# A change to a kernel

A Trainium2 kernel in Tile for eight cores. Each change is traced through the code before it is run; then its result is given, and at the end why.

## The inputs

From the reference program:

~~~python
D_MODEL = 1024
BATCH = 1
SEQ = 512
DEPTH = 2
DEC_BATCH = 1
DEC_SEQ = 256
PAST_LEN = 128
N_META = 16
BLOCK = 128
WINDOW = 128
N_HEADS = 8
N_KV_HEADS = 2
GQA_GROUP = N_HEADS // N_KV_HEADS
HEAD_DIM = 64
Q_DIM = N_HEADS * HEAD_DIM
KV_DIM = N_KV_HEADS * HEAD_DIM
POOL_DIM = D_MODEL // 2
POOL_WINDOWS = (2, 4, 8, 16)
N_POOL_GROUPS = len(POOL_WINDOWS)
POOL_GROUP = POOL_DIM // N_POOL_GROUPS
IN_DIM = Q_DIM + 2 * KV_DIM + POOL_DIM
MIX_DIM = Q_DIM + POOL_DIM
N_FOURIER_GROUPS = 4
FOURIER_GROUP = D_MODEL // N_FOURIER_GROUPS
D_FF = 2816
N_EVEN = (DEPTH + 1) // 2
N_ODD = DEPTH // 2
EPS = 1e-6
NEG_INF = -1e30
kernel_name = "hybrid_bidir_swa_pool_fnet_encoder"
_drawn_inputs = setup_float32
def setup_float32(seed: int = 0) -> dict:
    key = jax.random.key(0)
    ks = jax.random.split(key, 20)
    f32 = jnp.float32
    def nrm(k, shape, scale):
        return jax.random.normal(k, shape, f32) * scale
    def gain(k, shape):
        return 1.0 + 0.02 * jax.random.normal(k, shape, f32)
    return {
        "x_prompt": nrm(ks[0], (BATCH, SEQ, D_MODEL), 1.0),
        "x_sample": nrm(ks[1], (DEC_BATCH, DEC_SEQ, D_MODEL), 1.0),
        "meta_tokens": nrm(ks[2], (N_META, D_MODEL), 1.0),
        "norm_ffn1": gain(ks[3], (DEPTH, D_MODEL)),
        "ffn1_w_gate": nrm(ks[4], (DEPTH, D_MODEL, D_FF), D_MODEL ** -0.5),
        "ffn1_w_up": nrm(ks[5], (DEPTH, D_MODEL, D_FF), D_MODEL ** -0.5),
        "ffn1_w_down": nrm(ks[6], (DEPTH, D_FF, D_MODEL), D_FF ** -0.5),
        "norm_mix": gain(ks[7], (DEPTH, D_MODEL)),
        "w_in_ap": nrm(ks[8], (N_EVEN, D_MODEL, IN_DIM), D_MODEL ** -0.5),
        "attn_sink": nrm(ks[9], (N_EVEN, N_HEADS), 0.5),
        "pool_w": nrm(ks[10], (N_EVEN, N_POOL_GROUPS, POOL_GROUP, POOL_GROUP), POOL_GROUP ** -0.5),
        "pool_scale": gain(ks[11], (N_EVEN, POOL_DIM)),
        "w_out_ap": nrm(ks[12], (N_EVEN, MIX_DIM, D_MODEL), MIX_DIM ** -0.5),
        "w_out_fourier": nrm(ks[13], (N_ODD, D_MODEL, D_MODEL), D_MODEL ** -0.5),
        "norm_ffn2": gain(ks[14], (DEPTH, D_MODEL)),
        "ffn2_w_gate": nrm(ks[15], (DEPTH, D_MODEL, D_FF), D_MODEL ** -0.5),
        "ffn2_w_up": nrm(ks[16], (DEPTH, D_MODEL, D_FF), D_MODEL ** -0.5),
        "ffn2_w_down": nrm(ks[17], (DEPTH, D_FF, D_MODEL), D_FF ** -0.5),
        "norm_final": gain(ks[18], (D_MODEL,)),
    }
def setup_float32(seed=0):
    import zlib
    import numpy as np
    out = dict(_drawn_inputs(seed))
    spreads = {}
    factors = {'norm_ffn1': 5.222,
     'norm_mix': 3.657,
     'attn_sink': 60.352,
     'pool_scale': 5.024,
     'norm_ffn2': 6.078,
     'norm_final': 8.391}
    for name, (base, spread) in spreads.items():
        noise = np.random.default_rng([zlib.crc32(name.encode()), seed]).standard_normal(out[name].shape)
        drawn = base * np.exp(spread * noise) if base else spread * noise
        out[name] = __import__('jax').numpy.asarray(drawn.astype(out[name].dtype))
    for name, factor in factors.items():
        out[name] = (out[name] * factor).astype(out[name].dtype)
    return out
def setup_inputs():
    return {k: jnp.asarray(v).astype(jnp.bfloat16) for k, v in setup_float32(0).items()}
~~~

## The kernel

This version passes the check below. Lines that stand in the diff are not repeated here, as marked.

~~~python
import math
import ml_dtypes
import numpy as np
import concourse.bass as bass
import concourse.tile as tile
from concourse import mybir
BF = mybir.dt.bfloat16
F32 = mybir.dt.float32
I32 = mybir.dt.int32
AF = mybir.ActivationFunctionType
ALU = mybir.AluOpType
ALL = ("core_a", "core_b", "hbm")
GROUPS = [list(range(8))]
EPS = 1e-6
D = 1024
FF = 352
MT = [(0, 128), (128, 128), (256, 96)]
CH = [
    dict(name="P1", seq=0, pos=0, T=256, tiles=[(0, 128), (128, 128)]),
    dict(name="P2", seq=0, pos=256, T=272, tiles=[(0, 128), (128, 128), (256, 16)]),
    dict(name="S", seq=1, pos=0, T=272, tiles=[(0, 128), (128, 128), (256, 16)]),
]
SEQS = [528, 272]
SEQ_TILES = [[(128 * i, min(128, L - 128 * i)) for i in range((L + 127) // 128)] for L in SEQS]
def input_shard_spec():
    return {
        "ffn1_w_gate": (None, None, ALL),
        "ffn1_w_up": (None, None, ALL),
        "ffn1_w_down": (None, ALL, None),
        "ffn2_w_gate": (None, None, ALL),
        "ffn2_w_up": (None, None, ALL),
        "ffn2_w_down": (None, ALL, None),
        "norm_mix": (None, ALL),
        "norm_ffn2": (None, ALL),
        "norm_final": (ALL,),
        "attn_sink": (None, ALL),
        "pool_w": (None, ("core_a", "core_b"), "hbm", None),
        "pool_scale": (None, ("core_a", "core_b")),
        "w_out_fourier": (None, None, ALL),
    }
def _bf(a):
    return np.ascontiguousarray(np.asarray(a, dtype=np.float64).astype(np.float32).astype(ml_dtypes.bfloat16))
def _dft(n, rows, cols, scale, fn):
    k = (np.outer(rows, cols) % n).astype(np.float64)
    return fn(2 * np.pi * k / n) * scale
# ... lines 46 to 57 stand in the diff
    c["dftf"] = _bf(np.stack([cf, sf]).transpose(2, 0, 1, 3))
    for s, L in enumerate(SEQS):
        nt = len(SEQ_TILES[s])
        t = np.zeros((128, nt, 2, L))
        for i, (o, n) in enumerate(SEQ_TILES[s]):
            t[:n, i, 0] = _dft(L, np.arange(o, o + n), np.arange(L), L ** -0.5, np.cos)
            t[:n, i, 1] = -_dft(L, np.arange(o, o + n), np.arange(L), L ** -0.5, np.sin)
        c["dftl%d" % s] = _bf(t)
    nt = sum(len(x) for x in SEQ_TILES)
    pb = np.zeros((8, 128, nt, 144))
    for r in range(8):
        w = (2, 4, 8, 16)[r // 2]
        j = 0
        for s, L in enumerate(SEQS):
            B = np.zeros((L, L))
            for t in range(L):
                lo, hi = max(t - w // 2, 0), min(t + w - w // 2, L)
                B[lo:hi, t] = 1.0 / (hi - lo)
                B[t, t] -= 1.0
            for o, n in SEQ_TILES[s]:
                for q in range(144):
                    t = o - 8 + q
                    if 0 <= t < L:
                        pb[r, :n, j, q] = B[o : o + n, t]
                j += 1
    c["poolb"] = _bf(pb)
    return c
def kernel(tc, ins, outs):
    nc = tc.nc
    cst = {k: nc.inline_tensor(v, name="kc_" + k) for k, v in _consts().items()}
    pools = []
    def pool(name, bufs, psum=False):
        cm = tc.psum_pool(name=name, bufs=bufs) if psum else tc.sbuf_pool(name=name, bufs=bufs)
        pools.append(cm)
        return cm.__enter__()
    P = pool("persist", 1)
    X = pool("xload", 3)
    W = pool("work", 3)
    W2 = pool("work2", 2)
# ... lines 97 to 104 stand in the diff
        t = P.tile(shape, dt, name=name, tag=tag, bufs=3) if tag else P.tile(shape, dt, name=name)
        dma(t[:], src, eng)
        return t
    def x_rows(ch, off, n):
        src = ins["x_prompt"] if ch["seq"] == 0 else ins["x_sample"]
        a = ch["pos"] + off
        parts = []
        if a < 16:
            parts.append((0, 16 - a, ins["meta_tokens"][a:16, :]))
            parts.append((16 - a, n - (16 - a), src[0, 0 : a + n - 16, :]))
        else:
            parts.append((0, n, src[0, a - 16 : a - 16 + n, :]))
        return parts
    xt = {}
    def load_x(ci):
# ... lines 120 to 126 stand in the diff
        k = (f, l)
        if which == "g":
            wg[k] = load("wg%d%d" % k, [128, 8, FF], BF, ins["ffn%d_w_gate" % f][l].rearrange("(k p) f -> p k f", p=128), tag="wg")
        elif which == "u":
            wu[k] = load("wu%d%d" % k, [128, 8, FF], BF, ins["ffn%d_w_up" % f][l].rearrange("(k p) f -> p k f", p=128), tag="wu")
        else:
            t = P.tile([128, 3, D], BF, name="wd%d%d" % k, tag="wd", bufs=3)
            src = ins["ffn%d_w_down" % f][l]
# ... lines 135 to 162 stand in the diff
    nc.vector.memset(ones8[:], 1.0 / D)
    hb = [P.tile([128, 8, c["T"]], BF, name="hb" + c["name"]) for c in CH]
    own = [P.tile([128, c["T"]], BF, name="own" + c["name"]) for c in CH]
    row = [P.tile([1, c["T"]], BF, name="row" + c["name"]) for c in CH]
    rows = [P.tile([8, c["T"]], BF, name="rows" + c["name"]) for c in CH]
    send = [P.tile([128, 8, c["T"]], BF, name="send" + c["name"]) for c in CH]
    recv = [P.tile([128, 8, c["T"]], BF, name="recv" + c["name"]) for c in CH]
    h = [P.tile([128, c["T"]], F32, name="h" + c["name"]) for c in CH]
    rbc = [None] * 3
    rtok = [None] * 3
    def newton(v, out, n, tag):
        sh = W2.tile([128, n], I32, name="nsh", tag="nsh" + tag)
        nc.vector.tensor_single_scalar(sh[:], v[:].bitcast(I32), 1, op=ALU.logical_shift_right)
        y = W2.tile([128, n], F32, name="ny", tag="ny" + tag)
        nc.vector.tensor_scalar(y[:].bitcast(I32), sh[:], -1.0, float(0x5F3759DF), op0=ALU.mult, op1=ALU.add)
        for it in range(2):
            a = W2.tile([128, n], F32, name="na", tag="na" + tag)
            nc.vector.tensor_tensor(a[:], y[:], y[:], op=ALU.mult)
            b = W2.tile([128, n], F32, name="nb", tag="nb" + tag)
            nc.vector.scalar_tensor_tensor(b[:], in0=a[:], scalar=-0.5, in1=v[:], op0=ALU.mult, op1=ALU.mult)
            if it == 1:
                y2 = out
            else:
                y2 = W2.tile([128, n], F32, name="ny2", tag="ny2" + tag)
# ... lines 187 to 216 stand in the diff
            cc.wait_inc(cc.sems[0], inc, acquire=[recv[ci][:]])
    def exchange_ag(ci):
        with tc.collective(replica_groups=GROUPS, shared_outs=[hb[ci][:], rows[ci][:]], sems=2, stream="c%d" % ci) as cc:
            inc = cc.remote_dma_broadcast_einops(hb[ci][:], own[ci][:], remote_sem=cc.sems[0], repeat="R p f -> S p R f")
# ... lines 221 to 305 stand in the diff
    w_loc = P.tile([128, D], BF, name="w_loc")
    w_pg = P.tile([128, D], BF, name="w_pg")
# ... lines 308 to 314 stand in the diff
    poolb = P.tile([128, 8, 144], BF, name="poolb")
    sbufs = [P.tile([128, 385], F32, name="s_%d" % i) for i in range(3)]
    def load_mixer():
        wi = ins["w_in_ap"][0]
        offs = [pid_s * 64, (pid_s // 4) * 64 + 512, (pid_s // 4) * 64 + 640, pid_s * 64 + 768]
        for q in range(4):
            dma(w_in[:, :, 64 * q : 64 * q + 64], wi[:, bass.ds(offs[q], 64)].rearrange("(k p) f -> p k f", p=128))
        wo = ins["w_out_ap"][0]
        dma(w_loc[0:64, :], wo[bass.ds(pid_s * 64, 64), :])
# ... lines 324 to 342 stand in the diff
            nc.scalar.copy(w_loc[64:128, 512 * hf : 512 * hf + 512], pw[64:128, :])
    qT = [P.tile([64, L], BF, name="qT%d" % s) for s, L in enumerate(SEQS)]
# ... lines 345 to 414 stand in the diff
        for m in range(8):
            pd = PD.tile([128, 512], F32, name="pso", tag="pd")
            nc.tensor.matmul(pd[:, :T], w_loc[:, 128 * m : 128 * m + 128], mixT[s][:, pos : pos + T], start=True, stop=True)
            if m % 2:
                nc.vector.tensor_copy(send[ci][:, m, :], pd[:, :T])
            else:
                nc.scalar.copy(send[ci][:, m, :], pd[:, :T])
        exchange_rs(ci)
    wf = P.tile([128, 8, 128], BF, name="wf")
    dftf = P.tile([128, 2, 2, 256], BF, name="dftf")
    dftl = [P.tile([128, len(SEQ_TILES[s]), 2, L], BF, name="dftl%d" % s) for s, L in enumerate(SEQS)]
    wcs = P.tile([128, 8, 256], BF, name="wcs")
    ftok = [[P.tile([128, 256], BF, name="ft%d_%d" % (s, i)) for i in range(len(SEQ_TILES[s]))] for s in range(2)]
    def load_fourier():
        dma(wf[:], ins["w_out_fourier"][0].rearrange("(k p) f -> p k f", p=128))
        dma(dftf[:], cst["dftf"][:, :, :, :])
        for s in range(2):
            dma(dftl[s][:], cst["dftl%d" % s][:, :, :, :])
    def prep_fourier():
        wv = wf[:].rearrange("p (g k) f -> p g k f", k=2)
        ov = wcs[:].rearrange("p (g m) f -> p g m f", m=2)
        for cs in range(2):
            for m in range(2):
                pw = PD.tile([128, 4, 128], F32, name="pwf", tag="pd")
                for k in range(2):
                    nc.tensor.matmul(pw[:], dftf[:, cs, k, 128 * m : 128 * m + 128], wv[:, :, k, :], start=k == 0, stop=k == 1)
                nc.scalar.copy(ov[:, :, m, 128 * cs : 128 * cs + 128], pw[:])
# ... lines 442 to 453 stand in the diff
        pf = PD.tile([128, 512], F32, name="pf2", tag="pd")
        nt = len(SEQ_TILES[s])
        for i, (o, n) in enumerate(SEQ_TILES[s]):
            for cs in range(2):
                nc.tensor.matmul(pf[:, :T], ftok[s][i][:n, 128 * cs : 128 * cs + 128], dftl[s][:n, i, cs, pos : pos + T], start=i == 0 and cs == 0, stop=i == nt - 1 and cs == 1)
# ... lines 459 to 532 stand in the diff
~~~

## The check

Each version is built for the chip and then run in the instruction-level simulator with its race detector on. The run must end, and the outputs must be finite and agree with the reference within bounds. A version can fail by a data race, a semaphore race, a deadlock, NaN or inf, wrong values, a read of memory that it has not written, or a refusal by the build. The simulator fills memory that was never written with NaN and refuses most reads of bytes that still belong to an earlier tile. Tile gives a tile its slot at its first write; tiles of one tag take their slots in the order in which the code first writes them, while other ready work may be reordered; a deadlock over slots is found when the kernel is built. The race detector takes semaphore waits and drains, with what follows from them, as order. Queue order serves between TensorE's matmuls and transposes, except in the row-tile case below; on another engine it does not order a compute instruction's write after an earlier compute instruction's read, whatever the distance. It also counts as data races, when nothing orders them, two engines on one PSUM bank and 32-partition quadrant, reads included; two matmuls from different row tiles of one tiling mode into one bank and quadrant; and two Pool instructions in which different Q7 cores both read or both write the same 16 partitions, the cores being counted from each operand's start partition. A wait on an engine's compute instruction covers its earlier compute instructions. Most reads of SBUF or PSUM bytes last written under another tensor's name are refused, padding included.

## Change 1, to the kernel above

~~~diff
--- before.py
+++ after.py
@@ -46,12 +46,11 @@
 def _consts():
     c = {}
     c["ident"] = _bf(np.eye(128))
-    c["ident32"] = np.eye(128, dtype=np.float32)
     p = np.arange(128)[:, None]
     col = np.arange(384)[None, :]
     dist = np.abs(p + 128 - col)
     c["ndist"] = _bf(np.where(dist <= 128, -dist.astype(np.float64), -1e36))
-    c["slopes"] = np.ascontiguousarray(np.tile((2.0 ** -(np.arange(8) + 1.0))[None, :], (128, 1)).astype(np.float32))
+    c["slopes"] = np.ascontiguousarray(np.tile((2.0 ** -(np.arange(8) + 1.0))[:, None, None], (1, 128, 1)).astype(np.float32))
     fr = np.arange(256)
     cf = _dft(256, fr, fr, 1.0 / 16.0, np.cos).reshape(2, 128, 256)
     sf = _dft(256, fr, fr, 1.0 / 16.0, np.sin).reshape(2, 128, 256)
@@ -97,8 +96,6 @@
     PG = pool("pg", 2, True)
     PD = pool("pd", 3, True)
     PM = pool("pm", 1, True)
-    pid_s = nc.sync.partition_id()
-    pid_v = nc.vector.partition_id()
     def dma(out, in_, eng=None):
         return (eng or nc.sync).dma_start(out=out, in_=in_)
     def load(name, shape, dt, src, eng=None, tag=None):
@@ -120,7 +117,7 @@
         for ti, (o, n) in enumerate(CH[ci]["tiles"]):
             t = X.tile([128, D], BF, name="xt", tag="xt", bufs=5)
             for p0, pn, src in x_rows(CH[ci], o, n):
-                dma(t[p0 : p0 + pn, :], src, nc.scalar)
+                dma(t[p0 : p0 + pn, :], src)
             xt[ci, ti] = t
     wg, wu, wd = {}, {}, {}
     def load_w(f, l, which):
@@ -135,28 +132,27 @@
             dma(t[:, 0:2, :], src[0:256, :].rearrange("(k p) f -> p k f", p=128))
             dma(t[0:96, 2, :], src[256:352, :])
             wd[k] = t
-    def column(name, src1d):
-        a = P.tile([128, 1], BF, name=name + "b")
-        dma(a[:], src1d.rearrange("(p o) -> p o", o=1), nc.gpsimd)
-        b = P.tile([128, 1], F32, name=name)
-        nc.gpsimd.tensor_copy(b[:], a[:])
-        return b
+    ident = P.tile([128, 128], BF, name="ident")
+    grow = P.tile([16, 128], BF, name="grow")
+    gcol = P.tile([128, 16], F32, name="gcol")
+    grow1 = P.tile([1, 128], BF, name="grow1")
+    gcol1 = P.tile([128, 1], F32, name="gcol1")
+    G_MIX, G_F2, G_FIN, G_PS = [8, 9], [10, 11], 12, 13
     load_x(0)
-    g0bc = P.tile([128, D], BF, name="g0bc")
-    dma(g0bc[:], ins["norm_ffn1"][0:1, :].broadcast_to([128, D]))
-    ident = load("ident", [128, 128], BF, cst["ident"][:, :])
+    dma(ident[:], cst["ident"][:, :])
+    nc.gpsimd.memset(grow[:], 0.0)
+    nc.gpsimd.dma_start(out=grow[0:8, :], in_=ins["norm_ffn1"][0].rearrange("(k p) -> k p", p=128))
+    nc.gpsimd.dma_start(out=grow[8:10, :], in_=ins["norm_mix"][:, :])
+    nc.gpsimd.dma_start(out=grow[10:12, :], in_=ins["norm_ffn2"][:, :])
+    nc.gpsimd.dma_start(out=grow[12:13, :], in_=ins["norm_final"][:].rearrange("(o p) -> o p", o=1))
+    nc.gpsimd.dma_start(out=grow[13:14, :], in_=ins["pool_scale"][:, :])
     load_w(1, 0, "g")
     load_w(1, 0, "u")
+    load_w(1, 0, "d")
     load_x(1)
     load_x(2)
-    load_w(1, 0, "d")
-    ident32 = load("ident32", [128, 128], F32, cst["ident32"][:, :])
-    g_mix = [column("gmix%d" % l, ins["norm_mix"][l, :]) for l in range(2)]
-    g_f2 = [column("gf2%d" % l, ins["norm_ffn2"][l, :]) for l in range(2)]
-    pid_g = nc.gpsimd.partition_id()
-    g_f1 = column("gf11", ins["norm_ffn1"][1, bass.ds(pid_g * 128, 128)])
-    g_fin = column("gfin", ins["norm_final"][:])
-    pscale = column("pscale", ins["pool_scale"][0, :])
+    pid_s = nc.sync.partition_id()
+    pid_p = nc.tensor.partition_id()
     ones = P.tile([128, 1], BF, name="ones")
     nc.vector.memset(ones[:], 1.0)
     ones8 = P.tile([8, 1], BF, name="ones8")
@@ -187,30 +183,46 @@
             nc.vector.scalar_tensor_tensor(y2[:], in0=b[:], scalar=1.5, in1=y[:], op0=ALU.add, op1=ALU.mult)
             y = y2
         return out
-    def prologue(ci):
-        ch = CH[ci]
+    def prep_gains():
+        ps = PM.tile([128, 16], BF, name="psg0", tag="pm")
+        nc.tensor.transpose(ps[:], grow[:], ident[:16, :16])
+        nc.vector.tensor_copy(gcol[:], ps[:])
+    def pro_stats(ci):
+        ch = CH[ci]
+        nt = len(ch["tiles"])
+        v = W.tile([128, 3], F32, name="v", tag="v")
+        nc.vector.memset(v[:], 1.0)
+        ss = W.tile([128, 3], F32, name="ss0", tag="ss0")
         for ti, (o, n) in enumerate(ch["tiles"]):
             x = xt[ci, ti]
-            ss = W.tile([128, 1], F32, name="ss0", tag="ss0")
-            junk = W2.tile([128, D], BF, name="junk", tag="junk", bufs=1)
-            nc.scalar.activation(junk[:n, :], x[:n, :], AF.Square, accum_out=ss[:n, :])
-            v = W.tile([128, 1], F32, name="v0", tag="v0")
-            if n < 128:
-                nc.vector.memset(v[:], 1.0)
-            nc.vector.tensor_scalar(v[:n, :], ss[:n, :], 1.0 / D, EPS, op0=ALU.mult, op1=ALU.add)
-            r = W.tile([128, 1], F32, name="r0", tag="r0")
-            newton(v, r, 1, "p")
-            xn = W2.tile([128, D], BF, name="xn", tag="xn")
-            nc.vector.scalar_tensor_tensor(xn[:n, :], in0=x[:n, :], scalar=r[:n, :], in1=g0bc[:n, :], op0=ALU.mult, op1=ALU.mult)
+            junk = W2.tile([128, D], BF, name="junk", tag="junk")
+            if ci == 0 and ti == 1:
+                nc.vector.tensor_tensor_reduce(junk[:n, :], x[:n, :], x[:n, :], 1.0, 0.0, ALU.mult, ALU.add, ss[:n, ti : ti + 1])
+            else:
+                nc.scalar.activation(junk[:n, :], x[:n, :], AF.Square, accum_out=ss[:n, ti : ti + 1])
+        full = sum(1 for _, n in ch["tiles"] if n == 128)
+        nc.vector.tensor_scalar(v[:, :full], ss[:, :full], 1.0 / D, EPS, op0=ALU.mult, op1=ALU.add)
+        if full < nt:
+            n = ch["tiles"][-1][1]
+            nc.vector.tensor_scalar(v[:n, full:nt], ss[:n, full:nt], 1.0 / D, EPS, op0=ALU.mult, op1=ALU.add)
+        finish_stats(ci, v)
+    def pro_transpose(ci):
+        ch = CH[ci]
+        for ti, (o, n) in enumerate(ch["tiles"]):
+            x = xt[ci, ti]
             ps = PD.tile([128, 8, 128], BF, name="pst", tag="pd")
             for k in range(8):
-                nc.tensor.transpose(ps[:, k, :n], xn[:n, 128 * k : 128 * k + 128], ident[:n, :n])
-            (nc.scalar.copy if ti % 2 else nc.vector.tensor_copy)(hb[ci][:, :, o : o + n], ps[:, :, :n])
-            xs = W.tile([128, 128], BF, name="xs", tag="xs")
-            nc.vector.tensor_copy(xs[:n, :], x[:n, bass.ds(pid_v * 128, 128)])
-            ps2 = PM.tile([128, 128], BF, name="pst2", tag="pm")
-            nc.tensor.transpose(ps2[:, :n], xs[:n, :], ident[:n, :n])
-            nc.scalar.copy(h[ci][:, o : o + n], ps2[:, :n])
+                nc.tensor.transpose(ps[:, k, :n], x[:n, 128 * k : 128 * k + 128], ident[:n, :n])
+            ka = 5
+            nc.vector.tensor_tensor(hb[ci][:, 0:ka, o : o + n], ps[:, 0:ka, :n], gcol[:, 0:ka].unsqueeze(2).broadcast_to([128, ka, n]), op=ALU.mult)
+            for k in range(ka, 8):
+                nc.scalar.activation(hb[ci][:, k, o : o + n], ps[:, k, :n], AF.Copy, scale=gcol[:, k : k + 1])
+    def pro_resid(ci):
+        ch = CH[ci]
+        ps2 = PM.tile([128, 512], BF, name="pst2", tag="pm")
+        for ti, (o, n) in enumerate(ch["tiles"]):
+            nc.tensor.transpose(ps2[:, o : o + n], xt[ci, ti][:n, bass.ds(pid_p * 128, 128)], ident[:n, :n])
+        nc.scalar.copy(h[ci][:], ps2[:, : ch["T"]])
     def exchange_rs(ci):
         with tc.collective(replica_groups=GROUPS, shared_outs=[recv[ci][:]], sems=1, stream="c%d" % ci) as cc:
             inc = cc.remote_dma_broadcast_einops(recv[ci][:], send[ci][:], remote_sem=cc.sems[0], rearrange="R p S f -> S p R f")
@@ -221,85 +233,118 @@
             inc2 = cc.remote_dma_broadcast_einops(rows[ci][:], row[ci][:], remote_sem=cc.sems[1], repeat="R p f -> S (R p) f")
             cc.wait_inc(cc.sems[0], inc, acquire=[hb[ci][:]])
             cc.wait_inc(cc.sems[1], inc2, acquire=[rows[ci][:]])
-    def publish(ci, gain):
+    def publish1(ci, gain):
         T = CH[ci]["T"]
-        nc.vector.tensor_scalar(own[ci][:], h[ci][:], gain[:], None, op0=ALU.mult)
         sq = W.tile([128, 272], BF, name="sq", tag="sq")
         nc.scalar.activation(sq[:, :T], h[ci][:], AF.Square)
+        nc.vector.tensor_scalar(own[ci][:], h[ci][:], gain, None, op0=ALU.mult)
+        return sq
+    def publish2(ci, sq):
+        T = CH[ci]["T"]
         ps = PM.tile([1, 512], F32, name="pss", tag="pm")
         nc.tensor.matmul(ps[:, :T], ones[:], sq[:, :T], start=True, stop=True)
         nc.scalar.copy(row[ci][:], ps[:, :T])
         exchange_ag(ci)
-    def norm_in(ci, need_bc=True):
+    def finish_stats(ci, v):
+        r = W.tile([128, 3], F32, name="rt", tag="rt%d" % ci, bufs=2)
+        newton(v, r, 3, "n")
+        rh = W.tile([128, 3], BF, name="rh", tag="rh%d" % ci, bufs=2)
+        nc.vector.tensor_copy(rh[:], r[:])
+        rl = W.tile([128, 3], BF, name="rl", tag="rl%d" % ci, bufs=2)
+        nc.vector.tensor_tensor(rl[:], r[:], rh[:], op=ALU.subtract)
+        rtok[ci] = (r, rh, rl)
+    def norm_stats(ci):
         ch = CH[ci]
         nt = len(ch["tiles"])
+        v = W.tile([128, 3], F32, name="v", tag="v")
+        nc.vector.memset(v[:], 1.0)
         ps = PM.tile([128, 4], F32, name="psr", tag="pm")
         for i, (o, n) in enumerate(ch["tiles"]):
             nc.tensor.matmul(ps[:n, i : i + 1], rows[ci][:, o : o + n], ones8[:], start=True, stop=True)
-        v = W.tile([128, 3], F32, name="v", tag="v")
-        if any(n < 128 for _, n in ch["tiles"]):
-            nc.vector.memset(v[:, nt - 1 : nt], 1.0)
-            nc.vector.tensor_scalar(v[:, : nt - 1], ps[:, : nt - 1], EPS, None, op0=ALU.add)
+        full = sum(1 for _, n in ch["tiles"] if n == 128)
+        nc.vector.tensor_scalar(v[:, :full], ps[:, :full], EPS, None, op0=ALU.add)
+        if full < nt:
             n = ch["tiles"][-1][1]
-            nc.vector.tensor_scalar(v[:n, nt - 1 : nt], ps[:n, nt - 1 : nt], EPS, None, op0=ALU.add)
-        else:
-            nc.vector.tensor_scalar(v[:, :nt], ps[:, :nt], EPS, None, op0=ALU.add)
-            if nt < 3:
-                nc.vector.memset(v[:, nt:], 1.0)
-        r = W.tile([128, 3], F32, name="rt", tag="rt%d" % ci, bufs=2)
-        newton(v, r, 3, "n")
-        rtok[ci] = r
-        if need_bc:
-            pb = PM.tile([128, 512], F32, name="prb", tag="pm")
-            for i, (o, n) in enumerate(ch["tiles"]):
-                nc.tensor.matmul(pb[:, o : o + n], r[:n, i : i + 1].broadcast_to([n, 128]), ident32[:n, :n], start=True, stop=True)
-            b = W.tile([128, 272], F32, name="rb", tag="rb%d" % ci, bufs=1)
-            nc.scalar.copy(b[:, : ch["T"]], pb[:, : ch["T"]])
-            rbc[ci] = b
-    def ffn(ci, f, l, first=False):
+            nc.vector.tensor_scalar(v[:n, full:nt], ps[:n, full:nt], EPS, None, op0=ALU.add)
+        finish_stats(ci, v)
+    def norm_bc(ci):
+        ch = CH[ci]
+        _, rh, rl = rtok[ci]
+        pb = PM.tile([128, 512], F32, name="prb", tag="pm")
+        for i, (o, n) in enumerate(ch["tiles"]):
+            for j, t in enumerate((rh, rl)):
+                nc.tensor.matmul(pb[:, o : o + n], t[:n, i : i + 1].broadcast_to([n, 128]), ident[:n, :n], start=j == 0, stop=j == 1)
+        b = W.tile([128, 272], F32, name="rb", tag="rb%d" % ci, bufs=1)
+        nc.scalar.copy(b[:, : ch["T"]], pb[:, : ch["T"]])
+        rbc[ci] = b
+    def ffn(ci, f, l, first=False, hooks={}):
         T = CH[ci]["T"]
         key = (f, l)
-        if not first:
-            norm_in(ci)
         act = W2.tile([128, 3, 272], BF, name="act", tag="act")
-        for mi, (m0, mn) in enumerate(MT):
-            pg = PG.tile([128, 512], F32, name="psg", tag="g")
+        pgs, pus = {}, {}
+        def hook(n):
+            for fn in hooks.get(n, ()):
+                fn()
+        def gate(mi):
+            m0, mn = MT[mi]
+            pgs[mi] = pg = PG.tile([128, 512], F32, name="psg", tag="g")
             for k in range(8):
                 nc.tensor.matmul(pg[:mn, :T], wg[key][:, k, m0 : m0 + mn], hb[ci][:, k, :], start=k == 0, stop=k == 7)
-            pu = PG.tile([128, 512], F32, name="psu", tag="u")
+        def up(mi):
+            m0, mn = MT[mi]
+            pus[mi] = pu = PG.tile([128, 512], F32, name="psu", tag="u")
             for k in range(8):
                 nc.tensor.matmul(pu[:mn, :T], wu[key][:, k, m0 : m0 + mn], hb[ci][:, k, :], start=k == 0, stop=k == 7)
+        def elem(mi):
+            m0, mn = MT[mi]
             s = W.tile([128, 272], F32, name="sg", tag="sg")
-            if first:
-                nc.scalar.activation(s[:mn, :T], pg[:mn, :T], AF.Silu)
-            else:
-                t = W.tile([128, 272], F32, name="tg", tag="tg")
-                nc.vector.tensor_tensor(t[:mn, :T], pg[:mn, :T], rbc[ci][:mn, :T], op=ALU.mult)
-                nc.scalar.activation(s[:mn, :T], t[:mn, :T], AF.Silu)
-            nc.vector.tensor_tensor(act[:mn, mi, :T], pu[:mn, :T], s[:mn, :T], op=ALU.mult)
+            t = W.tile([128, 272], F32, name="tg", tag="tg")
+            nc.vector.tensor_tensor(t[:mn, :T], pgs[mi][:mn, :T], rbc[ci][:mn, :T], op=ALU.mult)
+            nc.scalar.activation(s[:mn, :T], t[:mn, :T], AF.Silu)
+            nc.vector.tensor_tensor(act[:mn, mi, :T], pus[mi][:mn, :T], s[:mn, :T], op=ALU.mult)
+        gate(0)
+        if first:
+            gate(1)
+            norm_bc(ci)
+            up(0)
+            elem(0)
+        else:
+            norm_stats(ci)
+            up(0)
+            gate(1)
+            norm_bc(ci)
+            elem(0)
+        hook("m0")
+        up(1)
+        elem(1)
+        hook("m1")
+        gate(2)
+        up(2)
+        elem(2)
+        hook("m2")
         for m in range(8):
             pd = PD.tile([128, 512], F32, name="psd", tag="pd")
             for ki, (k0, kn) in enumerate(MT):
                 nc.tensor.matmul(pd[:, :T], wd[key][:kn, ki, 128 * m : 128 * m + 128], act[:kn, ki, :T], start=ki == 0, stop=ki == 2)
-            if m % 2:
+            if m in (4, 6, 7):
                 nc.vector.tensor_copy(send[ci][:, m, :], pd[:, :T])
             else:
                 nc.scalar.copy(send[ci][:, m, :], pd[:, :T])
+            hook("d%d" % m)
         exchange_rs(ci)
+        hook("end")
     def reduce_add(ci, kind):
         T = CH[ci]["T"]
-        a = W2.tile([128, 4, 272], BF, name="ra", tag="ra")
+        a = W2.tile([128, 4, 272], BF, name="ra", tag="ra", bufs=1)
         nc.vector.tensor_tensor(a[:, :, :T], recv[ci][:, 0:4, :], recv[ci][:, 4:8, :], op=ALU.add)
-        b = W2.tile([128, 2, 272], F32, name="rb2", tag="rb2")
+        b = W2.tile([128, 2, 272], F32, name="rb2", tag="rb2", bufs=1)
         nc.vector.tensor_tensor(b[:, :, :T], a[:, 0:2, :T], a[:, 2:4, :T], op=ALU.add)
-        c = W2.tile([128, 272], F32, name="rc", tag="rc")
+        c = W2.tile([128, 272], F32, name="rc", tag="rc", bufs=1)
         nc.vector.tensor_tensor(c[:, :T], b[:, 0, :T], b[:, 1, :T], op=ALU.add)
         if kind == "ffn":
-            d = W2.tile([128, 272], F32, name="rd", tag="rd")
+            d = W2.tile([128, 272], F32, name="rd", tag="rd", bufs=1)
             nc.vector.scalar_tensor_tensor(d[:, :T], in0=c[:, :T], scalar=0.5, in1=rbc[ci][:, :T], op0=ALU.mult, op1=ALU.mult)
             nc.vector.tensor_tensor(h[ci][:], h[ci][:], d[:, :T], op=ALU.add)
-        elif kind == "ffn0":
-            nc.vector.scalar_tensor_tensor(h[ci][:], in0=c[:, :T], scalar=0.5, in1=h[ci][:], op0=ALU.mult, op1=ALU.add)
         else:
             nc.vector.tensor_tensor(h[ci][:], h[ci][:], c[:, :T], op=ALU.add)
     w_in = P.tile([128, 8, 256], BF, name="w_in")
@@ -308,7 +353,6 @@
     wpl = P.tile([64, 128], BF, name="wpl")
     negd = P.tile([128, 384], BF, name="negd")
     bias = P.tile([128, 384], F32, name="abias")
-    slp = P.tile([128, 8], F32, name="slp")
     slp1 = P.tile([128, 1], F32, name="slp1")
     sinkb = P.tile([128, 1], BF, name="sinkb")
     sink = P.tile([128, 1], F32, name="sink")
@@ -324,19 +368,22 @@
         dma(w_pg[:], wo[bass.ds((pid_s // 2) * 128 + 512, 128), :])
         dma(wpl[:], ins["pool_w"][0, 0])
         dma(negd[:], cst["ndist"][:, :])
-        dma(slp[:], cst["slopes"][:, :])
+        dma(slp1[:], cst["slopes"][bass.ds(pid_s, 1), :, :].rearrange("o p q -> (o p) q"))
+        dma(grow1[:], ins["norm_ffn1"][1:2, bass.ds(pid_s * 128, 128)])
         dma(sinkb[:], ins["attn_sink"][0:1, 0:1].broadcast_to([128, 1]))
         dma(poolb[:], cst["poolb"][bass.ds(pid_s, 1), :, :, :].rearrange("o p t q -> (o p) t q"))
     def prep_mixer():
-        nc.vector.tensor_copy(slp1[:], slp[:, bass.ds(pid_v, 1)])
-        nc.gpsimd.tensor_scalar(bias[:], negd[:], slp1[:], None, op0=ALU.mult)
+        pg1 = PM.tile([128, 2], BF, name="pg1", tag="pm")
+        nc.tensor.transpose(pg1[:, 0:1], grow1[:], ident[:1, :1])
+        nc.vector.tensor_copy(gcol1[:], pg1[:, 0:1])
+        nc.vector.tensor_scalar(bias[:], negd[:], slp1[:], None, op0=ALU.mult)
         nc.vector.tensor_copy(sink[:], sinkb[:])
         for s in sbufs:
             nc.vector.tensor_copy(s[:, 384:385], sinkb[:])
         pt = PM.tile([128, 128], BF, name="wplT", tag="pm")
         nc.tensor.transpose(pt[:, :64], wpl[:], ident[:64, :64])
         wplT = P.tile([128, 64], BF, name="wplT")
-        nc.scalar.activation(wplT[:], pt[:, :64], AF.Copy, scale=pscale[:])
+        nc.scalar.activation(wplT[:], pt[:, :64], AF.Copy, scale=gcol[:, G_PS : G_PS + 1])
         for hf in range(2):
             pw = PD.tile([128, 512], F32, name="pwc", tag="pd")
             nc.tensor.matmul(pw[64:128, :], wplT[:], w_pg[:, 512 * hf : 512 * hf + 512], start=True, stop=True)
@@ -345,70 +392,99 @@
     kT = [P.tile([64, L], BF, name="kT%d" % s) for s, L in enumerate(SEQS)]
     vu = [[P.tile([128, 128], BF, name="vu%d_%d" % (s, i)) for i in range(len(SEQ_TILES[s]))] for s in range(2)]
     mixT = [P.tile([128, L], BF, name="mixT%d" % s) for s, L in enumerate(SEQS)]
-    def in_proj(ci):
+    def in_proj(ci, hooks={}):
         ch = CH[ci]
         T, s, pos = ch["T"], ch["seq"], ch["pos"]
-        norm_in(ci)
+        def vproj(i):
+            o, n = ch["tiles"][i]
+            pv = PG.tile([128, 512], F32, name="pvu", tag="u")
+            for k in range(8):
+                nc.tensor.matmul(pv[:n, :128], hb[ci][:, k, o : o + n], w_in[:, k, 128:256], start=k == 0, stop=k == 7)
+            nc.scalar.activation(vu[s][(pos + o) // 128][:n, :], pv[:n, :128], AF.Copy, scale=rtok[ci][0][:n, i : i + 1])
         pq = PG.tile([128, 512], F32, name="pqk", tag="g")
         for k in range(8):
             nc.tensor.matmul(pq[:, :T], w_in[:, k, 0:128], hb[ci][:, k, :], start=k == 0, stop=k == 7)
+        norm_stats(ci)
+        vproj(0)
+        vproj(1)
+        norm_bc(ci)
         nc.vector.scalar_tensor_tensor(qT[s][:, pos : pos + T], in0=pq[0:64, :T], scalar=0.125, in1=rbc[ci][0:64, :T], op0=ALU.mult, op1=ALU.mult)
         nc.vector.tensor_tensor(kT[s][:, pos : pos + T], pq[64:128, :T], rbc[ci][64:128, :T], op=ALU.mult)
-        for i, (o, n) in enumerate(ch["tiles"]):
-            pv = PG.tile([128, 512], F32, name="pvu", tag="u")
-            for k in range(8):
-                nc.tensor.matmul(pv[:n, :128], hb[ci][:, k, o : o + n], w_in[:, k, 128:256], start=k == 0, stop=k == 7)
-            nc.scalar.activation(vu[s][(pos + o) // 128][:n, :], pv[:n, :128], AF.Copy, scale=rtok[ci][:n, i : i + 1])
+        if len(ch["tiles"]) > 2:
+            vproj(2)
+    class Attn:
+        def __init__(self, s, i):
+            self.s, self.i = s, i
+            L = SEQS[s]
+            self.q0, self.qn = SEQ_TILES[s][i]
+            self.k0, self.k1 = max(0, self.q0 - 128), min(L, self.q0 + 256)
+            self.kn = self.k1 - self.k0
+            self.lo = 384 - self.kn
+            self.kts = [j for j in range(len(SEQ_TILES[s])) if self.k0 <= SEQ_TILES[s][j][0] < self.k1]
+        def score(self, sb):
+            s, qn, lo = self.s, self.qn, self.lo
+            c0 = self.k0 - (self.q0 - 128)
+            ps = PG.tile([128, 512], F32, name="pqk2", tag="g")
+            nc.tensor.matmul(ps[:qn, : self.kn], qT[s][:, self.q0 : self.q0 + qn], kT[s][:, self.k0 : self.k1], start=True, stop=True)
+            m = W.tile([128, 1], F32, name="am", tag="am")
+            nc.vector.tensor_tensor_reduce(sb[:qn, lo:384], ps[:qn, : self.kn], bias[:qn, c0 : c0 + self.kn], 1.0, sink[:qn, :], ALU.add, ALU.max, m[:qn, :])
+            nm = W.tile([128, 1], F32, name="anm", tag="anm")
+            nc.vector.tensor_scalar(nm[:qn, :], m[:qn, :], -1.0, None, op0=ALU.mult)
+            self.pe = W.tile([128, 385], BF, name="ape", tag="ape")
+            self.den = W.tile([128, 1], F32, name="aden", tag="aden")
+            nc.scalar.activation(self.pe[:qn, lo:385], sb[:qn, lo:385], AF.Exp, bias=nm[:qn, :], accum_out=self.den[:qn, :])
+        def normalize(self):
+            qn, lo = self.qn, self.lo
+            rec = W.tile([128, 1], F32, name="arec", tag="arec")
+            nc.vector.reciprocal(rec[:qn, :], self.den[:qn, :])
+            self.pn = W.tile([128, 384], BF, name="apn", tag="apn")
+            nc.vector.tensor_scalar(self.pn[:qn, lo:384], self.pe[:qn, lo:384], rec[:qn, :], None, op0=ALU.mult)
+        def flip(self):
+            s, qn = self.s, self.qn
+            pt = PD.tile([128, 3, 128], BF, name="apt", tag="pd")
+            self.pT = W.tile([128, 3, 128], BF, name="apT", tag="apT")
+            for a, j in enumerate(self.kts):
+                ko, kk = SEQ_TILES[s][j]
+                c = self.lo + ko - self.k0
+                nc.tensor.transpose(pt[:kk, a, :qn], self.pn[:qn, c : c + kk], ident[:qn, :qn])
+            nf = sum(1 for j in self.kts if SEQ_TILES[s][j][1] == 128)
+            if nf:
+                nc.scalar.copy(self.pT[:, :nf, :qn], pt[:, :nf, :qn])
+            if nf < len(self.kts):
+                kk = SEQ_TILES[s][self.kts[-1]][1]
+                nc.vector.tensor_copy(self.pT[:kk, nf, :qn], pt[:kk, nf, :qn])
+        def mix(self):
+            s, i, qn, q0 = self.s, self.i, self.qn, self.q0
+            po = PG.tile([128, 512], F32, name="apo", tag="u")
+            base = 0 if s == 0 else len(SEQ_TILES[0])
+            srcs = [(i, 8, 0, qn)]
+            if i > 0:
+                srcs.append((i - 1, 136, 0, min(8, qn)))
+            if i + 1 < len(SEQ_TILES[s]):
+                srcs.append((i + 1, 0, qn - 8, 8))
+            for a, (j, b0, o0, w) in enumerate(srcs):
+                kk = SEQ_TILES[s][j][1]
+                nc.tensor.matmul(po[64:128, o0 : o0 + w], vu[s][j][:kk, 64:128], poolb[:kk, base + j, b0 : b0 + w], start=a == 0, stop=a == len(srcs) - 1)
+            for a, j in enumerate(self.kts):
+                kk = SEQ_TILES[s][j][1]
+                nc.tensor.matmul(po[0:64, :qn], vu[s][j][:kk, 0:64], self.pT[:kk, a, :qn], start=a == 0, stop=a == len(self.kts) - 1)
+            nc.vector.tensor_copy(mixT[s][:, q0 : q0 + qn], po[:, :qn])
     cnt = [0]
-    def attn_tile(s, i):
-        L = SEQS[s]
-        q0, qn = SEQ_TILES[s][i]
-        k0, k1 = max(0, q0 - 128), min(L, q0 + 256)
-        c0 = k0 - (q0 - 128)
-        kn = k1 - k0
-        sb = sbufs[cnt[0] % 3]
-        cnt[0] += 1
-        ps = PG.tile([128, 512], F32, name="pqk2", tag="g")
-        nc.tensor.matmul(ps[:qn, :kn], qT[s][:, q0 : q0 + qn], kT[s][:, k0:k1], start=True, stop=True)
-        lo = 384 - kn
-        m = W.tile([128, 1], F32, name="am", tag="am")
-        nc.vector.tensor_tensor_reduce(sb[:qn, lo:384], ps[:qn, :kn], bias[:qn, c0 : c0 + kn], 1.0, sink[:qn, :], ALU.add, ALU.max, m[:qn, :])
-        nm = W.tile([128, 1], F32, name="anm", tag="anm")
-        nc.vector.tensor_scalar(nm[:qn, :], m[:qn, :], -1.0, None, op0=ALU.mult)
-        pe = W.tile([128, 385], BF, name="ape", tag="ape")
-        den = W.tile([128, 1], F32, name="aden", tag="aden")
-        nc.scalar.activation(pe[:qn, lo:385], sb[:qn, lo:385], AF.Exp, bias=nm[:qn, :], accum_out=den[:qn, :])
-        rec = W.tile([128, 1], F32, name="arec", tag="arec")
-        nc.vector.reciprocal(rec[:qn, :], den[:qn, :])
-        pn = W.tile([128, 384], BF, name="apn", tag="apn")
-        nc.vector.tensor_scalar(pn[:qn, lo:384], pe[:qn, lo:384], rec[:qn, :], None, op0=ALU.mult)
-        kts = [j for j in range(len(SEQ_TILES[s])) if k0 <= SEQ_TILES[s][j][0] < k1]
-        pt = PD.tile([128, 3, 128], BF, name="apt", tag="pd")
-        pT = W.tile([128, 3, 128], BF, name="apT", tag="apT")
-        for a, j in enumerate(kts):
-            ko, kk = SEQ_TILES[s][j]
-            nc.tensor.transpose(pt[:kk, a, :qn], pn[:qn, lo + ko - k0 : lo + ko - k0 + kk], ident[:qn, :qn])
-        full = [a for a, j in enumerate(kts) if SEQ_TILES[s][j][1] == 128]
-        nf = len(full)
-        if nf:
-            nc.scalar.copy(pT[:, :nf, :qn], pt[:, :nf, :qn])
-        if nf < len(kts):
-            kk = SEQ_TILES[s][kts[-1]][1]
-            nc.vector.tensor_copy(pT[:kk, nf, :qn], pt[:kk, nf, :qn])
-        po = PG.tile([128, 512], F32, name="apo", tag="u")
-        for a, j in enumerate(kts):
-            kk = SEQ_TILES[s][j][1]
-            nc.tensor.matmul(po[0:64, :qn], vu[s][j][:kk, 0:64], pT[:kk, a, :qn], start=a == 0, stop=a == len(kts) - 1)
-        base = 0 if s == 0 else len(SEQ_TILES[0])
-        srcs = [(i, 8, 0, qn)]
-        if i > 0:
-            srcs.append((i - 1, 136, 0, min(8, qn)))
-        if i + 1 < len(SEQ_TILES[s]):
-            srcs.append((i + 1, 0, qn - 8, 8))
-        for a, (j, b0, o0, w) in enumerate(srcs):
-            kk = SEQ_TILES[s][j][1]
-            nc.tensor.matmul(po[64:128, o0 : o0 + w], vu[s][j][:kk, 64:128], poolb[:kk, base + j, b0 : b0 + w], start=a == 0, stop=a == len(srcs) - 1)
-        nc.vector.tensor_copy(mixT[s][:, q0 : q0 + qn], po[:, :qn])
+    def attention(jobs, after={}):
+        ts = [Attn(s, i) for s, i in jobs]
+        n = len(ts)
+        for t in range(n + 2):
+            if t < n:
+                ts[t].score(sbufs[cnt[0] % 3])
+                cnt[0] += 1
+            if 0 <= t - 1 < n:
+                ts[t - 1].normalize()
+            if 0 <= t - 2 < n:
+                ts[t - 2].mix()
+                for fn in after.get(t - 2, ()):
+                    fn()
+            if 0 <= t - 1 < n:
+                ts[t - 1].flip()
     def out_proj(ci):
         ch = CH[ci]
         T, s, pos = ch["T"], ch["seq"], ch["pos"]
@@ -442,12 +518,12 @@
     def fourier1(ci):
         ch = CH[ci]
         s, pos = ch["seq"], ch["pos"]
-        norm_in(ci, need_bc=False)
+        norm_stats(ci)
         for i, (o, n) in enumerate(ch["tiles"]):
             pf = PG.tile([128, 512], F32, name="pf1", tag="g" if i % 2 else "u")
             for k in range(8):
                 nc.tensor.matmul(pf[:n, :256], hb[ci][:, k, o : o + n], wcs[:, k, :], start=k == 0, stop=k == 7)
-            nc.scalar.activation(ftok[s][(pos + o) // 128][:n, :], pf[:n, :256], AF.Copy, scale=rtok[ci][:n, i : i + 1])
+            nc.scalar.activation(ftok[s][(pos + o) // 128][:n, :], pf[:n, :256], AF.Copy, scale=rtok[ci][0][:n, i : i + 1])
     def fourier2(ci):
         ch = CH[ci]
         T, s, pos = ch["T"], ch["seq"], ch["pos"]
@@ -459,74 +535,96 @@
         nc.vector.tensor_tensor(h[ci][:], h[ci][:], pf[:, :T], op=ALU.add)
     def final(ci):
         ch = CH[ci]
-        norm_in(ci, need_bc=False)
+        norm_stats(ci)
         for i, (o, n) in enumerate(ch["tiles"]):
             ps = PD.tile([128, 8, 128], BF, name="psf", tag="pd")
             for k in range(8):
                 nc.tensor.transpose(ps[:n, k, :], hb[ci][:, k, o : o + n], ident[:])
             ot = W2.tile([128, 8, 128], BF, name="ot", tag="ot")
-            nc.vector.tensor_scalar(ot[:n, 0:4], ps[:n, 0:4], rtok[ci][:n, i : i + 1], None, op0=ALU.mult)
-            nc.scalar.activation(ot[:n, 4:8], ps[:n, 4:8], AF.Copy, scale=rtok[ci][:n, i : i + 1])
+            nc.vector.tensor_scalar(ot[:n, 0:4], ps[:n, 0:4], rtok[ci][0][:n, i : i + 1], None, op0=ALU.mult)
+            nc.scalar.activation(ot[:n, 4:8], ps[:n, 4:8], AF.Copy, scale=rtok[ci][0][:n, i : i + 1])
             a = ch["pos"] + o
             skip = max(0, 16 - a)
             a0 = a + skip - 16
             dst = outs[ch["seq"]][0, a0 : a0 + n - skip, :]
             dma(dst, ot[skip:n].rearrange("p k f -> p (k f)"))
-    C3 = range(3)
-    for c in C3:
-        prologue(c)
-        ffn(c, 1, 0, first=True)
-        if c == 0:
-            load_mixer()
-            load_w(2, 0, "g")
-            load_w(2, 0, "u")
-            load_w(2, 0, "d")
-    prep_mixer()
-    for c in C3:
-        reduce_add(c, "ffn0")
-        publish(c, g_mix[0])
-        if c == 0:
-            load_w(1, 1, "g")
-            load_w(1, 1, "u")
-            load_w(1, 1, "d")
-            load_fourier()
-            load_w(2, 1, "g")
-            load_w(2, 1, "u")
-            load_w(2, 1, "d")
-    for c in C3:
-        in_proj(c)
-    for i in range(len(SEQ_TILES[0])):
-        attn_tile(0, i)
-    out_proj(0)
-    out_proj(1)
-    for i in range(len(SEQ_TILES[1])):
-        attn_tile(1, i)
-    out_proj(2)
-    prep_fourier()
-    for c in C3:
-        reduce_add(c, "mix")
-        publish(c, g_f2[0])
-    for c in C3:
-        ffn(c, 2, 0)
-    for c in C3:
-        reduce_add(c, "ffn")
-        publish(c, g_f1)
-    for c in C3:
-        ffn(c, 1, 1)
-    for c in C3:
-        reduce_add(c, "ffn")
-        publish(c, g_mix[1])
-    for c in C3:
-        fourier1(c)
-    for c in C3:
-        fourier2(c)
-        publish(c, g_f2[1])
-    for c in C3:
-        ffn(c, 2, 1)
-    for c in C3:
-        reduce_add(c, "ffn")
-        publish(c, g_fin)
-    for c in C3:
-        final(c)
+    def pub_hooks(ci, kind, gain):
+        st = {}
+        def a():
+            reduce_add(ci, kind)
+            st["sq"] = publish1(ci, gain)
+        def b():
+            publish2(ci, st["sq"])
+        return a, b
+    def col(i):
+        return gcol[:, i : i + 1]
+    def run():
+        prep_gains()
+        pro_stats(0)
+        pro_transpose(0)
+        ffn(0, 1, 0, first=True, hooks={"m0": [lambda: pro_resid(0)], "m1": [lambda: pro_stats(1), lambda: pro_transpose(1)], "d7": [lambda: pro_resid(1)]})
+        load_mixer()
+        for q in "gud":
+            load_w(2, 0, q)
+        a, b = pub_hooks(0, "ffn", col(G_MIX[0]))
+        ffn(1, 1, 0, first=True, hooks={"m1": [lambda: pro_stats(2), lambda: pro_transpose(2)], "m2": [a], "d5": [b], "d7": [lambda: pro_resid(2)]})
+        for q in "gud":
+            load_w(1, 1, q)
+        load_fourier()
+        for q in "gud":
+            load_w(2, 1, q)
+        a, b = pub_hooks(1, "ffn", col(G_MIX[0]))
+        ffn(2, 1, 0, first=True, hooks={"m0": [prep_mixer], "m2": [a], "d5": [b]})
+        in_proj(0)
+        in_proj(1)
+        a, b = pub_hooks(2, "ffn", col(G_MIX[0]))
+        attention([(0, 0), (0, 1), (0, 2), (0, 3), (0, 4)], {1: [lambda: out_proj(0), a, b], 4: [lambda: out_proj(1)]})
+        prep_fourier()
+        in_proj(2)
+        a, b = pub_hooks(0, "mix", col(G_F2[0]))
+        attention([(1, 0), (1, 1), (1, 2)], {0: [a, b], 2: [lambda: out_proj(2)]})
+        a, b = pub_hooks(1, "mix", col(G_F2[0]))
+        a()
+        b()
+        a, b = pub_hooks(2, "mix", col(G_F2[0]))
+        ffn(0, 2, 0, hooks={"m2": [a], "d5": [b]})
+        a, b = pub_hooks(0, "ffn", gcol1[:])
+        ffn(1, 2, 0, hooks={"m2": [a], "d5": [b]})
+        a, b = pub_hooks(1, "ffn", gcol1[:])
+        ffn(2, 2, 0, hooks={"m2": [a], "d5": [b]})
+        a, b = pub_hooks(2, "ffn", gcol1[:])
+        ffn(0, 1, 1, hooks={"m2": [a], "d5": [b]})
+        a, b = pub_hooks(0, "ffn", col(G_MIX[1]))
+        ffn(1, 1, 1, hooks={"m2": [a], "d5": [b]})
+        a, b = pub_hooks(1, "ffn", col(G_MIX[1]))
+        ffn(2, 1, 1, hooks={"m2": [a], "d5": [b]})
+        fourier1(0)
+        fourier1(1)
+        sq = []
+        for c in range(2):
+            fourier2(c)
+            sq.append(publish1(c, col(G_F2[1])))
+        for c in range(2):
+            publish2(c, sq[c])
+        a, b = pub_hooks(2, "ffn", col(G_MIX[1]))
+        a()
+        b()
+        fourier1(2)
+        fourier2(2)
+        s2 = publish1(2, col(G_F2[1]))
+        publish2(2, s2)
+        ffn(0, 2, 1)
+        a, b = pub_hooks(0, "ffn", col(G_FIN))
+        ffn(1, 2, 1, hooks={"m2": [a], "d5": [b]})
+        a, b = pub_hooks(1, "ffn", col(G_FIN))
+        ffn(2, 2, 1, hooks={"m1": [lambda: final(0)], "m2": [a], "d5": [b]})
+        a, b = pub_hooks(2, "ffn", col(G_FIN))
+        final(1)
+        a()
+        b()
+        final(2)
+    ET = mybir.EngineType
+    with tc.manual_schedule(engines={ET.PE, ET.Activation, ET.DVE}):
+        run()
     for cm in reversed(pools):
         cm.__exit__(None, None, None)
~~~

### Trace

1. Diff in order.
- `_consts`: `ident32` goes; `slopes` becomes (8,128,1).
- `pid_v` goes, `pid_s` moves later, `pid_p` on TensorE is new; x loads move to the sync queue; the first down weight loads before x chunks 1 and 2.
- `column` and `g0bc` give way to `grow` [16,128], `gcol`, `grow1`, `gcol1`.
- `prologue` splits into `pro_stats`, `pro_transpose`, `pro_resid`; `publish` and `norm_in` are split too, with `rh`/`rl` bf16 halves.
- `ffn` gains hooks and a new order, tags `g`, `u`, `pd`, `pm`; four scratch tags in `reduce_add` drop to one buffer.
- `load_mixer`/`prep_mixer` fetch `slp1` and `grow1`; `bias` moves to VectorE.
- `in_proj`, `Attn` and `attention` are pipelined; `fourier1` and `final` take `rtok[ci][0]`.
- `run()` sits in `manual_schedule` over PE, Activation and DVE.

2. Gains. `memset(grow[:], 0.0)` writes all 16 rows. DMAs then write rows 0:8 (1024 = 8 x 128), 8:10, 10:12, 12:13 and 13:14. Per core `norm_mix` is [2,128] and `norm_final` [128]; `pool_scale` is 512 over four, [1,128]. The transpose with `ident[:16, :16]` gives [128,16], matching `G_MIX`, `G_F2`, 12 and 13. Memset and DMAs overlap in one tile, so Tile orders them. Rows 14 and 15 hold zero, not NaN.

3. `grow1` and `slp1`. Does anything read them before a write? `load_mixer()` is called after `ffn(0, ...)`, and `prep_mixer` is hook `m0` of the third ffn, so the DMAs come first. `slopes[bass.ds(pid_s,1)]` folds to [128,1], holding 2^-(r+1) for core r, the old column. The transpose into `pg1[:, 0:1]` has one 2-byte column; the Trainium skill's PSUM page says an odd last slot is paired with zero. The zero lands in `pg1[:, 1]`, inside the same two-column tile, and only column 0 is read.

4. Statistics. Chunk P1: tiles 2, `full` = 2; both `ss` columns are written, one by ScalarE and one by VectorE; `v` column 2 keeps 1.0. Chunk P2: `full` = 2, column 2 is written on 16 rows; the other 112 hold 1.0 from the memset. `newton` thus reads only written bytes. The new `tensor_tensor_reduce` has the same argument order as the one in attention, with an immediate 0.0 start and op add: a sum of squares.

5. `pro_transpose`. `ps` is 8 x 128 bf16, 2048 bytes, one bank. VectorE reads chunks 0 to 4 while ScalarE reads 5 to 7. Can both be on the bank at once? It is one tensor, and Tile's bank tracker serialises a same-bank pair of different engines within a tensor. The operands are one PSUM tensor plus an SBUF gain, legal for VectorE; the output is SBUF bf16. For n = 16 the transposes have even width, so pairs land properly. `hb` is filled for all eight k.

6. `pro_resid`. `xt[...][:n, bass.ds(pid_p * 128, 128)]` uses a register owned by the engine that consumes it. Offsets run 0 to 896, width 128, inside 1024. Output columns 0:128, 128:256 and 256:272 are written; the copy reads exactly T. bf16 [128,512] is 1024 bytes. Nothing accumulates, so clearing the bank's bits between transposes is harmless.

7. x slots: five buffers, eight tiles. Tile 5 takes slot 0 after chunk 0's tile 0 is released by `pro_resid(0)` at `m0` of ffn 0; tile 7 takes tile 2's slot after `pro_resid(1)` at `d7`. Chunk 2 is first wanted at `m1` of ffn 1. Could a sync DMA block what these releases need? Gate, up and down weights for ffn 0 are all issued before `load_x(2)`, and sync is not under manual order. No cycle forms. Weight tag `wg` has three buffers; its fourth load, (2,1), waits for (1,0), last read in the third first ffn. That ffn needs `grow1`, `w_loc` and others loaded before it, so this closes as well.

8. PSUM slots under fixed order. Banks: `g` 2, `u` 2, `pd` 3, `pm` 1, total 8. First ffn: gate 0 and gate 1 fill `g`; `elem(0)` frees one and `elem(1)` the other before gate 2. Up 0, 1, 2 meet the same frees. `pm`: each user (`prep_gains`, `norm_bc`, `norm_stats`, `publish2`, `pro_resid`, `pg1` then `pt`) emits its evacuation before the next allocation. Hook `final(0)` at `m1` uses `pm`, `pd`, `ot`; no held `pd` exists then. Attention trip t = 2: score 2 takes `g`, normalize 1, mix 0 takes `u`, flip 1 takes `pd`; `ape`, `aden`, `apT` outlive one trip with three buffers. The last trip, t = n+1, only mixes. Every slot wait points backward in the code.

9. Single-buffer `rb%d`. Is an old `rbc` still due to be read at a new `norm_bc`? Chunk 0: ffn 0 sets it, `reduce_add(0)` runs in ffn(1)'s `m2`, and `in_proj(0)` resets it later. Chunk 2: its reduce runs inside attention before `in_proj(2)`. Later ffns repeat this pattern. `rt`, `rh`, `rl` have two buffers and at most one live use. `ra`, `rb2`, `rc`, `rd` die inside `reduce_add`.

10. `norm_bc` arithmetic. For each column range, start with `rh`, add `rl`: the group finishes before the next range's start clears bits, and clearing leaves data. `rh + rl` recovers nearly the fp32 value. The first ffn now carries unnormalised activations: gate times `rbc`, silu, raw up, and `reduce_add` multiplies c by `rbc` and 0.5. Algebra matches the old `ffn0`, with normalisation moved out.

11. Attention data. `mix` for tile 1 needs `vu[0][2]`; `in_proj(1)` precedes it. `out_proj(0)` after job 1 covers columns 0:256, both mixed. Pool matmuls on partitions 64:128 now precede attention's on 0:64: different quadrants, so `start` in one leaves the other's bits.

12. Exchanges. Per chunk, from each ffn or `out_proj` on, the order is reduce-scatter, reduce, gather, use. `fourier1(0)` and `(1)` precede either `fourier2`, so all five `ftok[0]` tiles exist. `fourier1(2)` follows chunk 2's gather. All cores issue the same order. `final(1)` follows ffn(2)'s hooks, which gather chunk 1. The ready-signal body inside the collective is not printed.

13. Space: `g0bc` 2048, `ident32` 512, `xn` 4096 and 6528 bytes of scratch copies leave; `junk` adds 2048 and the rest is small. Usage shrinks.

14. No fault follows from the lines. The riskiest new access is the split bank read in `pro_transpose`, closed by Tile's same-tensor bank ordering; the register-addressed PE operand and fixed order over full slots are next, closed by steps 6 to 8. The forecast is a pass, with residual doubt over builder acceptance.

Verdict before the run: it passes the check (chance of passing: 76 in 100).

### Result

The version passed the check.

## Why change 1 passed

A near version deadlocked:

~~~text
concourse.bass_interp.DeadlockException: Deadlock detected!
Tile xt_150 (needed by I-151, InstDMACopy from kernel.py::100) is waiting for a slot of tag 'xt' (without tag= or offset=, a tile's tag is its name) of pool 'xload' (bufs=5); all of that tag's slots are held by xt_139, xt_141, xt_143, xt_145, xt_148.
Tile wg21_726 (needed by I-727, InstDMACopy from kernel.py::100) is waiting for a slot of tag 'wg' of pool 'persist' (bufs=3); all of that tag's slots are held by wg10_132, wg11_715, wg20_488.
Tile wu21_728 (needed by I-729, InstDMACopy from kernel.py::100) is waiting for a slot of tag 'wu' of pool 'persist' (bufs=3); all of that tag's slots are held by wu10_134, wu11_717, wu20_490.
[cut]
~~~

From that version to this one:

~~~diff
--- before.py
+++ after.py
@@ -563,10 +563,10 @@
         pro_stats(0)
         pro_transpose(0)
-        ffn(0, 1, 0, first=True, hooks={"m1": [lambda: pro_stats(1), lambda: pro_transpose(1)], "d7": [lambda: pro_resid(0)]})
+        ffn(0, 1, 0, first=True, hooks={"m0": [lambda: pro_resid(0)], "m1": [lambda: pro_stats(1), lambda: pro_transpose(1)], "d7": [lambda: pro_resid(1)]})
         load_mixer()
         for q in "gud":
             load_w(2, 0, q)
         a, b = pub_hooks(0, "ffn", col(G_MIX[0]))
-        ffn(1, 1, 0, first=True, hooks={"m1": [lambda: pro_stats(2), lambda: pro_transpose(2)], "m2": [a], "d5": [b], "d7": [lambda: pro_resid(1)]})
+        ffn(1, 1, 0, first=True, hooks={"m1": [lambda: pro_stats(2), lambda: pro_transpose(2)], "m2": [a], "d5": [b], "d7": [lambda: pro_resid(2)]})
         for q in "gud":
             load_w(1, 1, q)
@@ -575,5 +575,5 @@
             load_w(2, 1, q)
         a, b = pub_hooks(1, "ffn", col(G_MIX[0]))
-        ffn(2, 1, 0, first=True, hooks={"m0": [prep_mixer], "m2": [a], "d5": [b], "d7": [lambda: pro_resid(2)]})
+        ffn(2, 1, 0, first=True, hooks={"m0": [prep_mixer], "m2": [a], "d5": [b]})
         in_proj(0)
         in_proj(1)
~~~

The place most easily broken is tag `xt`: `bufs=5` for eight x tiles (2 + 3 + 3), while `manual_schedule` fixes program order on TensorE, ScalarE and VectorE. The deciding rule, in line with the check and the message: a tile gets its slot at its first write, and an old tile gives its slot up only after its last use. Chunk 2's three tiles therefore need both P1 slots and one P2 slot. The last reader of a chunk's x tiles is `pro_resid`.

The passing version puts `pro_resid(1)` in `d7` of `ffn(0, 1, 0, ...)`. That precedes `pro_stats(2)` and `pro_transpose(2)` in `m1` of the next ffn, which are the first readers of chunk 2.

The near version had `pro_resid(1)` in `d7` of `ffn(1, 1, 0, ...)`, behind that `m1`. The transposes of chunk 2 needed its third tile, and the tile needed a P2 slot. The message fits: the spacing of ids and DMA counts makes the holders xt_139, xt_141, xt_143 likely P2's tiles, xt_145 and xt_148 S's first two, and xt_150 S's third. P1's tiles are absent, so they had been released. The `wg` and `wu` waits follow: wg10_132 and wu10_134 stay held because the first-layer ffns never finish.

On a chip. No chip run of this version is shown, and a pass in the simulator leaves that open.

The trace in hindsight. The forecast was right. Step 7 decided it: five buffers against eight tiles, "tile 7 takes tile 2's slot after `pro_resid(1)` at `d7`", and chunk 2 first wanted at `m1` of the next ffn. The near version's run confirms that exact dependency. No conclusion is false, but some details are. Step 7 lists `w_loc` among what the third first ffn needs loaded, while `prep_mixer` only writes its rows 64:128; the loaded tile it reads there is `w_pg`. Step 8 says that the last attention trip only mixes, while it also runs the `after` hooks, `out_proj(1)` and `out_proj(2)`. The recounts hold: 8 PSUM banks, 2048 bytes for `ps`, 6528 bytes of scratch copies, five `ftok[0]` tiles. Step 12 rested on how `tc.collective` signals readiness, which is not printed; the bodies of `exchange_rs` and `exchange_ag` are printed in full between the kernel and the diff. The pass settles, for the build and simulator, the doubts about builder acceptance, the register-addressed TensorE operand and the fixed order over full PSUM slots.

To carry over. When work is moved into hooks under a fixed engine order, find in each tag the last use of each old tile whose slot is needed again and check that it comes, in that order, before the first instruction of the ordered engines that writes or reads the tile that must take its slot.
